# A change to a kernel

A Trainium2 kernel in raw Bass. Each change is traced through the code before it is run; then its result is given, and at the end why.

## The inputs

From the reference program:

~~~python
D_MODEL = 1024
BATCH = 1
SEQ = 256
DEPTH = 2
N_A_LAYERS = DEPTH // 2
N_B_LAYERS = DEPTH - N_A_LAYERS
D_RNN = D_MODEL
LRU_BLOCKS = 4
LRU_BLOCK_W = D_RNN // LRU_BLOCKS
CONV_W = 4
LRU_C = 8.0
N_HEADS = 8
HEAD_DIM = D_MODEL // N_HEADS
ROT_DIM = HEAD_DIM // 4
ROPE_THETA = 500000.0
MOBA_BLOCK = 256
MOBA_TOPK = 3
Q_CHUNK = 64
N_EXPERTS = 64
N_GROUPS = 8
TOPK_GROUPS = 4
TOPK_EXPERTS = 8
D_EXPERT = 256
D_SHARED = 256
ROUTED_SCALE = 2.5
MOE_ROW_BLOCK = 256
PLE_DIM = 256
DN_ALPHA = (2 * DEPTH) ** 0.25
DN_BETA = (8 * DEPTH) ** -0.25
LN_EPS = 1e-5
kernel_name = 'yoco_rglru_moba_moe_deepnorm'
~~~

The reference program's inputs, by name, type and shape:

~~~text
x: float32 [1, 256, 1024]
p: float32 [2, 1, 256, 256]
ln_g: float32 [2, 2, 1024]
ln_b: float32 [2, 2, 1024]
a_w_in: float32 [1, 1024, 2048]
a_b_in: float32 [1, 2048]
a_conv_w: float32 [1, 4, 1024]
a_conv_b: float32 [1, 1024]
a_gate_a_w: float32 [1, 4, 256, 256]
a_gate_a_b: float32 [1, 4, 256]
a_gate_i_w: float32 [1, 4, 256, 256]
a_gate_i_b: float32 [1, 4, 256]
a_lambda: float32 [1, 1024]
a_w_out: float32 [1, 1024, 1024]
kv_ln_g: float32 [1024]
kv_ln_b: float32 [1024]
w_kv: float32 [1024, 2048]
b_w_q: float32 [1, 1024, 1024]
b_w_o: float32 [1, 1024, 1024]
router_w: float32 [2, 1024, 64]
router_b: float32 [2, 64]
exp_w_gate: float32 [2, 64, 1024, 256]
exp_w_up: float32 [2, 64, 1024, 256]
exp_w_down: float32 [2, 64, 256, 1024]
sh_w_gate: float32 [2, 1024, 256]
sh_w_up: float32 [2, 1024, 256]
sh_w_down: float32 [2, 256, 1024]
ple_w: float32 [2, 256, 1024]
ple_gate_w: float32 [2, 1024, 1024]
~~~

## The kernel

This version passes the check below. Parts that the changes do not touch are left out, as marked.

~~~python
from contextlib import ExitStack
import numpy as np
import concourse.bass as bass
from concourse import mybir
F32 = mybir.dt.float32
F32R = mybir.dt.float32r
BF16 = mybir.dt.bfloat16
I32 = mybir.dt.int32
ALU = mybir.AluOpType
ACT = mybir.ActivationFunctionType
AX_X = mybir.AxisListType.X
P = 128
D = 1024
KC = D // P
T = 256
TC = T // P
HALF = 512
NH, DH = 8, 128
ROT = DH // 4
HR = ROT // 2
NE, NG, EPG = 64, 8, 8
TOPG, TOPE = 4, 8
DE = 256
FC = DE // P
ROUTED_SCALE = 2.5
PLE = 256
LAYERS = 2
ALPHA = float((2 * LAYERS) ** 0.25)
LN_EPS = 1e-5
KV_NORM = 2
LRU_C = 8.0
SCALE = float(DH) ** -0.5
CAP = 64
NJ = T // CAP
OVER = 32
NCOL = NJ * NE + 1
NOBLK = NJ * NE
TABLE = NE + OVER + 8
NITER_MIN = NE // 4
NITER_MAX = (NE + OVER) // 4
AWAY = 1000.0
UNIT = 2048
NUNITS = 18
EXPERT = 3 * UNIT
GU = KC * 2 * DE
C_ID, C_IOTA, C_ROPE = 0, P, P + CAP
C_QM = C_ROPE + TC * 2 * ROT
C_LT = C_QM + (NJ - 1) * NE
C_KK = C_LT + NG * NG
C_S1 = C_KK + 8
C_N = C_S1 + 1
V_BIN, V_CW, V_CB, V_GA, V_GI, V_LAM, V_KG, V_KB, V_N = 0, 16, 48, 56, 64, 72, 80, 88, 96
def build(nc, xt_d, x_d, pt_d, cst_d, cstb_d, chan_d, rows_d, tab_d, win_d, gates_d, wout_d, shared_d,
          router_d, experts_d, ple_d, pgate_d, wkv_d, wq_d, wo_d, out_d):
    ctx = ExitStack()
    with ctx:
        def sb(name, shape, dt=F32):
            return ctx.enter_context(nc.sbuf_tensor(name, shape, dt))
        def sem(name):
            return ctx.enter_context(nc.semaphore(name))
# ... lines 61 to 63 left out
        R = sb("scratch", [P, 3, KC, T])
        z_at, lnp_at, scratch_at = (base + i * TC * D * 4 for i in range(3))
        def split(name, shape, offset):
            return nc.alloc_sbuf_tensor_at(name, shape, F32R, offset=offset)
        W = sb("weights", [P, NUNITS, UNIT])
# ... lines 69 to 89 left out
        def cut(n):
            at[0] += n
            assert at[0] <= 3 * KC * T
            return flat[:, at[0] - n:at[0]]
        def cut_split(name, shape):
            n = int(np.prod(shape[1:]))
            at[0] += n
            return split(name, shape, scratch_at + (at[0] - n) * 4)
# ... lines 98 to 100 left out
        oh = cut_split("onehot", [P, TC, 2 * P])
        ohw = cut(TC * P).rearrange("p (c s) -> p c s", c=TC)
        sg = cut(DE)
        hh = cut(DE)
        hT = cut(DE).rearrange("p (f s) -> p f s", f=FC)
        ohT = cut_split("onehot_T", [P, T])
        y_hi = cut_split("y_hi", [P, D])
        y_lo = cut_split("y_lo", [P, D])
        wslot = sb("slot_weight", [P, 1])
        routw = flat[:, 4 * D:5 * D].rearrange("p (k e) -> p k e", k=KC)
        rt = flat[:, 5 * D:6 * D].rearrange("p (a c e) -> p a c e", a=8, c=TC)
        shT = R2[:, D:D + TC * DE].rearrange("p (f c s) -> p f c s", f=FC, c=TC)
        rankt = sb("rankt", [P, TC, NCOL])
        wgtt = sb("wgtt", [P, TC, NCOL])
        score, choice, cm, mrep, selm, w8 = (rt[:, i] for i in range(6))
        cmp2 = rt[:, 6:8]
# ... lines 117 to 132 left out
        PS = ctx.enter_context(nc.psum_tensor("ps", [P, 8, HALF], F32))
        ident = cst[:, C_ID:C_ID + P]
        iota = cst[:, C_IOTA:C_IOTA + CAP]
        small = sem("small_loaded")
        xt_in = sem("xT_loaded")
# ... lines 138 to 145 left out
        def S(name):
            if name not in names:
                names[name] = sem(name)
            return names[name]
        loaded_at, loads_of = {}, [0] * NUNITS
        def planned(name, u):
            loads_of[u] += 16
            loaded_at[name] = (u, loads_of[u])
            return u
        def E(s):
            return W[:, 3 * s:3 * s + 3, :].rearrange("p a n -> p (a n)")
# ... lines 157 to 183 left out
        def unit(name):
            return W[:, loaded_at[name][0], :]
        def kmajor(name):
            return unit(name).rearrange("p (k n) -> p k n", k=2)
        def arrived(eng, name):
            u, n = loaded_at[name]
            eng.wait_ge(unit_sem[u], n)
        def link(eng, s, counter, ins):
            counter[0] += 1
            ins.then_inc(s, 1)
            eng.wait_ge(s, counter[0])
        block = ctx.enter_context(nc.Block())
        @block.sync
        def _(sp):
            def load(name, src):
                sp.dma_start(unit(name), src).then_inc(unit_sem[loaded_at[name][0]], 16)
            def expert(L, s, e):
                sp.dma_start(E(s)[:, 0:GU], experts_d[L, e, :, 0:GU]).then_inc(S(f"gu{s // 2}_loaded_{L}"), 16)
                sp.dma_start(E(s)[:, GU:EXPERT], experts_d[L, e, :, GU:EXPERT]).then_inc(S(f"down{s // 2}_loaded_{L}"), 16)
# ... lines 203 to 219 left out
            expert(0, 1, 1)
            for i, u in enumerate(("sh2_0", "pg0_0", "pg1_0", "pg2_0")):
                sp.wait_ge(S("yb_mm"), 2 * i + 2)
                load(u, shared_d[0, 2] if i == 0 else pgate_d[0, i - 1])
# ... lines 224 to 226 left out
            def expert_loop(L):
                sp.wait_ge(S("table"), 1 * L + 1)
                n = sp.value_load(tab[0:1, L, 0, TABLE - 1:TABLE], min_val=NITER_MIN, max_val=NITER_MAX)
                with sp.Fori(1, n) as i:
                    for b in range(2):
                        es = [sp.value_load(tab[0:1, L, 1, bass.ds(i * 4 + 2 * b + s, 1)], min_val=0, max_val=NE - 1)
                              for s in range(2)]
                        sp.wait_ge(S(f"gu_mm_{L}"), i * 2 + (b - 1))
                        for s in range(2):
                            sp.dma_start(E(2 * b + s)[:, 0:GU],
                                         experts_d[L, bass.ds(es[s], 1), :, 0:GU].rearrange("a p n -> (a p) n")
                                         ).then_inc(S(f"gu{b}_loaded_{L}"), 16)
                        sp.wait_ge(S(f"down_mm_{L}"), i * 4 + (2 * b - 2))
                        for s in range(2):
                            sp.dma_start(E(2 * b + s)[:, GU:EXPERT],
                                         experts_d[L, bass.ds(es[s], 1), :, GU:EXPERT].rearrange("a p n -> (a p) n")
                                         ).then_inc(S(f"down{b}_loaded_{L}"), 16)
                last = sp.value_load(tab[0:1, L, 0, TABLE - 2:TABLE - 1], min_val=NITER_MIN - 1, max_val=NITER_MAX - 1)
                return n, last
            sp.wait_ge(S("shared_gu_mm"), TC)
            load("pg3_0", pgate_d[0, 3])
            load("ple_0", ple_d[0])
            sp.wait_ge(S("shared_down_mm"), 1)
            load("wk0", wkv_d[0, 0])
            n, last = expert_loop(0)
            sp.wait_ge(S("down_mm_0"), last * 4 + 2)
            for i in range(1, 4):
                load(f"wk{i}", wkv_d[0, i])
# ... lines 255 to 281 left out
            for c in range(TC):
                for h in range(2):
                    sp.wait_ge(S("x_out"), 4 + 2 * c + h + 1)
                    sp.dma_start(out_d[0, P * c:P * c + P, HALF * h:HALF * h + HALF],
                                 x_res[:, c, HALF * h:HALF * h + HALF]).then_inc(out_s, 16)
            sp.wait_ge(out_s, 16 * TC * 2)
        @block.tensor
        def _(pe):
            def mm(out, lhsT, rhs, first, last, shared_bank=False):
                return nc.tensor.matmul(out, lhsT, rhs, start=first, stop=last, skip_group_check=shared_bank)
            def bank(b, n=HALF):
                return PS[:, b, 0:n]
            pe.wait_ge(xt_in, 16)
            for b in range(KC):
# ... lines 296 to 300 left out
                for k in range(KC):
                    m = mm(bank(4 + b % 4, T), w[:, b % 2, k, :], xT[:, k, :], k == 0, k == KC - 1)
                m.then_inc(S("xb_mm"), 1)
            def gates(b):
# ... lines 305 to 311 left out
                for g in range(2):
                    w = unit(f"gates{g}").rearrange("p (n c d) -> p n c d", n=4, c=2)
                    for cc in range(2):
                        m = mm(PS[:, b % 4, g * T:g * T + T], w[:, n, cc, dc * P:dc * P + P],
                               xc[:, 2 * n + cc, :], cc == 0, cc == 1)
                m.then_inc(S("gate_mm"), 1)
            def y_block(b):
                if b % 2 == 0:
                    arrived(pe, f"win{4 + b // 2}")
                if b < 4:
                    pe.wait_ge(S("xb_out"), KC - 3 + b)
                else:
                    pe.wait_ge(S("gelu"), b - 3)
                w = unit(f"win{4 + b // 2}").rearrange("p (b k c) -> p b k c", b=2, k=KC)
                for k in range(KC):
                    m = mm(bank(4 + b % 4, T), w[:, b % 2, k, :], xT[:, k, :], k == 0, k == KC - 1)
                m.then_inc(S("yb_mm"), 1)
            for b in range(6):
# ... lines 330 to 334 left out
                y_block(b)
            pe.wait_ge(S("gate_out"), 2 * KC)
            for i in range(4):
                arrived(pe, f"wout{i}")
            pe.wait_ge(S("hy"), 1)
            for c in range(TC):
                for h in range(2):
                    for k in range(KC):
                        m = mm(bank(2 * c + h), yv[:, k, c * P:c * P + P],
                               kmajor(f"wout{k // 2}")[:, k % 2, h * HALF:h * HALF + HALF], k == 0, k == KC - 1)
                    m.then_inc(S("mix_mm"), 1)
            def transposes(src):
                for q in range(4):
                    for kk in range(2):
                        for c in range(TC):
                            k = 2 * q + kk
                            m = nc.tensor.transpose(PS[:, 4 + q, (2 * kk + c) * P:(2 * kk + c + 1) * P],
                                                    src[:, c, k * P:k * P + P], ident)
                    m.then_inc(S("xT_mm"), 1)
            def moe(L):
                pe.wait_ge(S("x1_out"), 4 * L + 2 * TC)
                transposes(x_res)
                for q in range(4):
                    pe.wait_ge(S("xT_out"), 4 * 3 * L + q + 1)
                pe.wait_ge(S("router_loaded"), 16 * (L + 1))
                for c in range(TC):
                    for k in range(KC):
                        m = mm(PS[:, 4, c * P:c * P + P], xT[:, k, c * P:c * P + P], routw[:, k, :], k == 0, k == KC - 1)
                m.then_inc(S("logit_mm"), 1)
                arrived(pe, f"sh0_{L}")
                arrived(pe, f"sh1_{L}")
                for c in range(TC):
                    for k in range(KC):
                        u = unit(f"sh{k // 4}_{L}").rearrange("p (k n) -> p k n", k=4)
                        m = mm(bank(5 + c), xT[:, k, c * P:c * P + P], u[:, k % 4, :], k == 0, k == KC - 1)
                    m.then_inc(S("shared_gu_mm"), 1)
                pe.wait_ge(S("picked"), 1 * L + 1)
                for c in range(TC):
                    for cc in range(c + 1):
                        mm(PS[:, 7, c * NE:c * NE + NE], upper_b if cc == c else ones_b, selb[:, cc, :],
                           cc == 0, cc == c)
                for cc in range(TC):
                    m = mm(PS[:, 7, TC * NE:TC * NE + NE], ones_b, selb[:, cc, :], cc == 0, cc == TC - 1)
                m.then_inc(S("rank_mm"), 1)
                pe.wait_ge(S("scored"), 1 * L + 1)
                for c in range(TC):
                    pe.wait_ge(S("shared_h"), 2 * L + c + 1)
                    for f in range(FC):
                        m = nc.tensor.transpose(PS[:, 4, (f * TC + c) * P:(f * TC + c + 1) * P],
                                                (sg, hh)[c][:, f * P:f * P + P], ident)
                    m.then_inc(S("shared_t_mm"), 1)
                pe.wait_ge(S("shared_t_out"), 1 * L + 1)
                arrived(pe, f"sh2_{L}")
                for c in range(TC):
                    for h in range(2):
                        for f in range(FC):
                            m = mm(bank(2 * c + h), shT[:, f, c, :],
                                   kmajor(f"sh2_{L}")[:, f, h * HALF:h * HALF + HALF], f == 0, False, True)
                m.then_inc(S("shared_down_mm"), 1)
                pe.wait_ge(S("over"), 1 * L + 1)
                mm(PS[0:1, 7, 256:256 + OVER], ovs[0:OVER, 0:1], ident[0:OVER, 0:OVER], True, True
                   ).then_inc(S("over_mm"), 1)
                def gather(q, bank_no):
                    for kk in range(2):
                        k = 2 * q + kk
                        for j, part in enumerate((x_hi, x_lo)):
                            for c in range(TC):
                                m = mm(PS[:, bank_no, kk * 2 * P:(kk + 1) * 2 * P], part[:, c, k * P:k * P + P],
                                       oh[:, c, :], j == 0 and c == 0, j == 1 and c == TC - 1)
                    m.then_inc(S(f"gather_mm_{L}"), 1)
                def scatter(last):
                    for c in range(TC):
                        for j, part in enumerate((y_hi, y_lo)):
                            for h in range(2):
                                m = mm(bank(2 * c + h), ohT[:, c * P:c * P + P], part[:, h * HALF:h * HALF + HALF],
                                       False, last and j == 1, True)
                    m.then_inc(S(f"scatter_mm_{L}"), 1)
                pe.wait_ge(S("x_split"), 2 * L + 2)
                pe.wait_ge(S(f"onehot_{L}"), 1)
                pe.wait_ge(S("table"), L + 1)
                for q in range(4):
                    gather(q, 4 + q)
                pe.sem_inc(S(f"turn_mm_{L}"), 1)
                n = pe.value_load(tab[0:1, L, 0, TABLE - 1:TABLE], min_val=NITER_MIN, max_val=NITER_MAX)
                with pe.Fori(0, n) as i:
                    for b in range(2):
                        g = i * 2 + b
                        pe.wait_ge(S(f"gu{b}_loaded_{L}"), i * 32 + 32)
                        if b == 0:
                            pe.wait_ge(S(f"gathered_{L}"), i * 4 + 4)
                        pe.wait_ge(S(f"hidden_{L}"), g + 1)
                        for k in range(KC):
                            for s in range(2):
                                m = mm(PS[s * CAP:s * CAP + CAP, 6, :], xg[:, k, b * P + s * CAP:b * P + s * CAP + CAP],
                                       E(2 * b + s)[:, k * 2 * DE:(k + 1) * 2 * DE], k == 0, k == KC - 1, True)
                        m.then_inc(S(f"gu_mm_{L}"), 1)
                        pe.wait_ge(S(f"y_out_{L}"), g * 2 + 2)
                        if b == 1:
                            pe.wait_ge(S(f"onehot_{L}"), i + 2)
                            gather(0, 4)
                            gather(1, 5)
                        pe.wait_ge(S(f"turned_{L}"), g + 1)
                        scatter(False)
                        if b == 1:
                            for q in (2, 3):
                                pe.wait_ge(S(f"gathered_{L}"), i * 4 + (3 + q))
                                gather(q, 2 + q)
                        pe.wait_ge(S(f"hidden_{L}"), g + 2)
                        for f in range(FC):
                            nc.tensor.transpose(PS[:, 7, f * P:f * P + P], hh[:, f * P:f * P + P], ident)
                        for c in range(TC):
                            m = nc.tensor.transpose(PS[:, 7, (2 + c) * P:(3 + c) * P], ohw[:, c, :], ident)
                        m.then_inc(S(f"turn_mm_{L}"), 1)
                        pe.wait_ge(S(f"down{b}_loaded_{L}"), i * 32 + 32)
                        pe.wait_ge(S(f"hidT_{L}"), g + 1)
                        if b == 1:
                            pe.wait_ge(S(f"gathered_{L}"), i * 4 + 8)
                        for h in range(2):
                            for f in range(FC):
                                for s in range(2):
                                    m = mm(PS[s * CAP:s * CAP + CAP, 4 + h, :], hT[:, f, s * CAP:s * CAP + CAP],
                                           E(2 * b + s)[:, GU + f * D + h * HALF:GU + f * D + h * HALF + HALF],
                                           f == 0, f == FC - 1, True)
                            m.then_inc(S(f"down_mm_{L}"), 1)
                pe.wait_ge(S(f"y_out_{L}"), n * 4 + 2)
                pe.wait_ge(S(f"turned_{L}"), n * 2 + 1)
                scatter(True)
            def ple(L):
                arrived(pe, f"ple_{L}")
                if L:
                    pe.wait_ge(S("ple_in_1"), 16)
                pe.wait_ge(S("moe_read"), 1 * L + 1)
                for t in range(TC * 2):
                    c, h = t // 2, t % 2
                    for k in range(2):
                        m = mm(bank(t), ptk[:, k, c * P:c * P + P],
                               kmajor(f"ple_{L}")[:, k, h * HALF:h * HALF + HALF], k == 0, k == 1)
                m.then_inc(S("ple_mm"), 1)
                pe.wait_ge(S("x2_out"), 4 * L + 2 * TC)
                transposes(x_res)
                for q in range(4):
                    pe.wait_ge(S("xT_out"), 4 * (3 * L + 1) + q + 1)
                    arrived(pe, f"pg{q}_{L}")
                for t in range(TC * 2):
                    c, h = t // 2, t % 2
                    for k in range(KC):
                        m = mm(bank(4 + t), xT[:, k, c * P:c * P + P],
                               kmajor(f"pg{k // 2}_{L}")[:, k % 2, h * HALF:h * HALF + HALF], k == 0, k == KC - 1)
                    m.then_inc(S("pgate_mm"), 1)
            moe(0)
            ple(0)
            pe.wait_ge(S("x_out"), TC * 2)
            transposes(x_res)
            pe.wait_ge(S("norm_z"), TC * (KV_NORM + 1))
            for q in range(4):
                for kk in range(2):
                    for c in range(TC):
                        k = 2 * q + kk
                        m = nc.tensor.transpose(PS[:, q, (2 * kk + c) * P:(2 * kk + c + 1) * P],
                                                z[:, c, k * P:k * P + P], ident)
                m.then_inc(S("hT_mm"), 1)
            for k in range(KC):
                pe.wait_ge(S("hT_out"), k + 1)
            def project(lhs, name, done, banks_free):
                for i in range(4):
                    arrived(pe, f"{name}{i}")
                for t in range(TC * 2):
                    c, h = t // 2, t % 2
                    if banks_free:
                        pe.wait_ge(S(banks_free), t + 1)
                    for k in range(KC):
                        m = mm(bank(4 + t), lhs[:, k, c * P:c * P + P],
                               kmajor(f"{name}{k // 2}")[:, k % 2, h * HALF:h * HALF + HALF], k == 0, k == KC - 1)
                    m.then_inc(S(done), 1)
            def head_transposes():
                for q in range(4):
                    for kk in range(2):
                        for c in range(TC):
                            m = nc.tensor.transpose(PS[:, q, (2 * kk + c) * P:(2 * kk + c + 1) * P],
                                                    tokm[:, c, (2 * q + kk) * P:(2 * q + kk + 1) * P], ident)
                    m.then_inc(S("heads_mm"), 1)
            for q in range(4):
                pe.wait_ge(S("xT_out"), 4 * 2 + q + 1)
            project(hkT, "wk", "k_mm", None)
            project(hkT, "wv", "v_mm", "k_rope")
            head_transposes()
            project(xT, "wq", "q_mm", "v_out")
            pe.wait_ge(S("q_rope"), 4)
            for q in range(4):
                pe.wait_ge(S("heads_out"), q + 1)
            head_transposes()
            for q in range(4):
                pe.wait_ge(S("heads_out"), 4 + q + 1)
            def head_scores(h):
                b = 4 + h % 2
                if h >= 2:
                    pe.wait_ge(S("exped"), h - 1)
                mm(PS[:, b, 0:P], qT[:, h, 0:P], kT[:, h, 0:P], True, False, True)
                mm(PS[:, b, 0:P], ident_b, causal_b, False, True, True)
                mm(PS[:, b, P:3 * P], qT[:, h, P:T], kT[:, h, :], True, False, True)
                mm(PS[:, b, 2 * P:3 * P], ident_b, causal_b, False, True, True).then_inc(S("score_mm"), 1)
            def head_turn(h):
                b = 6 + h % 2
                pe.wait_ge(S("probs"), h + 1)
                if h >= 2:
                    pe.wait_ge(S("probT_out"), h - 1)
                for j in range(3):
                    m = nc.tensor.transpose(PS[:, b, j * P:j * P + P], prob[:, h % 2, j * P:j * P + P], ident)
                m.then_inc(S("probT_mm"), 1)
            def head_values(h):
                b, o = (h // 2) % 2, (h % 2) * T
                pe.wait_ge(S("probT_out"), h + 1)
                if h >= 4 and h % 2 == 0:
                    pe.wait_ge(S("oT_out"), h // 2 - 1)
                mm(PS[:, b, o:o + T], vt[:, 0, h * P:h * P + P], prT[:, h % 2, 0:T], True, False, True)
                mm(PS[:, b, o + P:o + T], vt[:, 1, h * P:h * P + P], prT[:, h % 2, T:3 * P], False, True, True
                   ).then_inc(S("value_mm"), 1)
            for i in range(NH + 2):
# ... lines 553 to 561 left out
            for c in range(TC):
                for h in range(2):
                    for k in range(KC):
                        m = mm(bank(2 * c + h), oT[:, k, c * P:c * P + P],
                               kmajor(f"wo{k // 2}")[:, k % 2, h * HALF:h * HALF + HALF], k == 0, k == KC - 1)
                    m.then_inc(S("mix_mm"), 1)
            moe(1)
            ple(1)
        @block.scalar
        def _(act):
            def a(out, in_, f, **kw):
                return nc.scalar.activation(out, in_, f, **kw)
# ... lines 574 to 578 left out
            def load_norm(n):
                act.dma_start(lnp[:, :, :], rows_d[2 * n * D:2 * (n + 1) * D].rearrange("(a l e) -> a l e", a=1, l=2)
                              .broadcast_to([P, 2, D])).then_inc(S("norm_loaded"), 16)
# ... lines 582 to 611 left out
            def norm(q):
                for c in range(TC):
                    act.wait_ge(S("norm_var"), TC * q + c + 1)
                    a(lnv[:, c, 0:1], mv[:, c, 1:2], ACT.Sqrt, bias=eps[:, 0:1]).then_inc(S("norm_sd"), 1)
                    act.wait_ge(S("norm_rstd"), TC * q + c + 1)
                    a(z[:, c, :], (x_res if q == KV_NORM else z)[:, c, :], ACT.Identity, scale=lnv[:, c, 1:2],
                      bias=lnv[:, c, 2:3]).then_inc(S("norm_z"), 1)
            def even_banks(dst, name, n, first_bank=4):
                for q in (0, 2):
                    act.wait_ge(S(f"{name}_mm"), 4 * n + q + 1)
                    if q:
                        act.wait_ge(S(f"{name}_out"), 4 * n + q)
                    a(dst[:, 2 * q:2 * q + 2, :].rearrange("p k t -> p (k t)"), PS[:, first_bank + q, :], ACT.Copy
                      ).then_inc(S(f"{name}_out"), 1)
            def moe(L):
# ... lines 627 to 633 left out
                for c in range(TC):
                    act.wait_ge(S("shared_gu_mm"), 2 * L + c + 1)
                    a((sg, hh)[c], PS[:, 5 + c, 0:DE], ACT.Silu).then_inc(S("shared_silu"), 1)
                def gathered(q, bank_no):
                    a(xg[:, 2 * q:2 * q + 2, :].rearrange("p k s -> p (k s)"), PS[:, bank_no, :], ACT.Copy
                      ).then_inc(S(f"gathered_{L}"), 1)
# ... lines 640 to 644 left out
                with act.Fori(0, n) as i:
                    for b in range(2):
                        g = i * 2 + b
                        act.wait_ge(S(f"gu_mm_{L}"), g + 1)
                        act.wait_ge(S(f"hidden_{L}"), g + 1)
                        a(sg, PS[:, 6, 0:DE], ACT.Silu).then_inc(S(f"silu_{L}"), 1)
                        if b == 1:
                            for q in range(4):
# ... lines 653 to 655 left out
                        for h in range(2):
                            act.wait_ge(S(f"down_mm_{L}"), g * 2 + h + 1)
                            a(y_hi[:, h * HALF:h * HALF + HALF], PS[:, 4 + h, :], ACT.Copy, scale=wslot[:, 0:1]
                              ).then_inc(S(f"y_hi_{L}"), 1)
                load_norm(2 * L + 1)
            def ple(L):
                norm(3 * L + 1)
                even_banks(xT, "xT", 3 * L + 1)
                if L == 0:
                    load_norm(2)
                    act.wait_ge(S("ple_mm"), 1)
                    act.dma_start(ptk[:, :, :], pt_d[:, 1]).then_inc(S("ple_in_1"), 16)
                for t in range(TC * 2):
                    act.wait_ge(S("pgate_mm"), 4 * L + t + 1)
                    a(z[:, t // 2, (t % 2) * HALF:(t % 2) * HALF + HALF], PS[:, 4 + t, :], ACT.Sigmoid
                      ).then_inc(S("pgate"), 1)
            moe(0)
# ... lines 673 to 679 left out
            def copy_heads(done, mm_done):
                for t in range(TC * 2):
                    act.wait_ge(S(mm_done), t + 1)
                    a(tokm[:, t // 2, (t % 2) * HALF:(t % 2) * HALF + HALF], PS[:, 4 + t, :], ACT.Copy
                      ).then_inc(S(done), 1)
            act.wait_ge(S("hT_mm"), 4)
            copy_heads("k_copied", "k_mm")
            for t in range(TC * 2):
                act.wait_ge(S("v_mm"), t + 1)
                a(vt[:, t // 2, (t % 2) * HALF:(t % 2) * HALF + HALF], PS[:, 4 + t, :], ACT.Copy
                  ).then_inc(S("v_out"), 1)
            even_banks(kT, "heads", 0, 0)
# ... lines 692 to 694 left out
            def turned(h):
                act.wait_ge(S("probT_mm"), h + 1)
                if h >= 2:
                    act.wait_ge(S("value_mm"), h - 1)
                a(prT[:, h % 2, :], PS[:, 6 + h % 2, 0:3 * P], ACT.Copy).then_inc(S("probT_out"), 1)
            def heads_done(j):
                act.wait_ge(S("value_mm"), 2 * j + 2)
                a(oT[:, 2 * j:2 * j + 2, :].rearrange("p k t -> p (k t)"), PS[:, j % 2, :], ACT.Copy
                  ).then_inc(S("oT_out"), 1)
            for i in range(NH + 3):
# ... lines 705 to 712 left out
                if 1 <= i <= NH:
                    turned(i - 1)
                if i >= 3 and i % 2 == 1:
                    heads_done((i - 3) // 2)
            act.dma_start(routw, router_d).then_inc(S("router_loaded"), 16)
# ... lines 718 to 720 left out
        def _(pool):
            nc.gpsimd.memset(pads[:, :, 0:3], 0.0).then_inc(S("pads0"), 1)
            nc.gpsimd.memset(eps[:, :], LN_EPS).then_inc(S("pads0"), 1)
            nc.gpsimd.memset(onesr[:, :], 1.0).then_inc(S("pads0"), 1)
            nc.gpsimd.memset(rankt[:, :, NOBLK:NCOL], -AWAY).then_inc(S("pads0"), 1)
            nc.gpsimd.memset(wgtt[:, :, NOBLK:NCOL], 0.0).then_inc(S("pads0"), 1)
            pool.wait_ge(S("pads0"), 5)
            nc.gpsimd.memset(ovs[:, 2:4], 0.0).then_inc(zero_ok, 1)
            def moe(L):
                pool.wait_ge(S("x_split"), 2 * L + 1)
                nc.gpsimd.tensor_tensor(x_lo[:, :, :], x_res[:, :, :], x_hi[:, :, :].bitcast(F32), ALU.subtract
                                        ).then_inc(S("x_split"), 1)
                pool.wait_ge(S("table"), L + 1)
                for part in (y_hi, y_lo):
                    nc.gpsimd.memset(part[:, :].bitcast(F32), 0.0).then_inc(S(f"y_out_{L}"), 1)
                nc.gpsimd.memset(ohT[:, :].bitcast(F32), 0.0).then_inc(S(f"turned_{L}"), 1)
            moe(0)
            moe(1)
        @block.vector
        def _(dve):
            count = [0]
            def step(ins):
                link(dve, chain, count, ins)
# ... lines 744 to 791 left out
            def norm_stats(c, src):
                for h in range(2):
                    ins = v.bn_stats(stats[:, c, h, :], src[:, c, h * HALF:h * HALF + HALF])
                step(ins)
                v.bn_aggr(mv[:, c, :], stats[:, c, :, :].rearrange("p a b -> p (a b)")).then_inc(S("norm_var"), 1)
            def norm_scale(q, c):
                dve.wait_ge(S("norm_sd"), TC * q + c + 1)
                step(v.reciprocal(lnv[:, c, 1:2], lnv[:, c, 0:1]))
                v.scalar_tensor_tensor(lnv[:, c, 2:3], mv[:, c, 0:1], -1.0, lnv[:, c, 1:2], ALU.mult, ALU.mult
                                       ).then_inc(S("norm_rstd"), 1)
            def norm_gain(q, n, out):
                dve.wait_ge(S("norm_loaded"), 16 * (n + 1))
                for c in range(TC):
                    dve.wait_ge(S("norm_z"), TC * q + c + 1)
                    for h in range(2):
                        hs = slice(h * HALF, h * HALF + HALF)
                        v.tensor_tensor(x_res[:, c, hs], z[:, c, hs], lnp[:, 0, hs], ALU.mult).then_inc(chain, 1)
                        count[0] += 1
                    for h in range(2):
                        hs = slice(h * HALF, h * HALF + HALF)
                        dve.wait_ge(chain, count[0] - 1 + h)
                        v.tensor_tensor(x_res[:, c, hs], x_res[:, c, hs], lnp[:, 1, hs], ALU.add).then_inc(S(out), 1)
            def residual(c, h):
                hs = slice(h * HALF, h * HALF + HALF)
                return v.scalar_tensor_tensor(z[:, c, hs], x_res[:, c, hs], ALPHA, PS[:, 2 * c + h, :], ALU.mult, ALU.add)
            def norm1(L):
                for c in range(TC):
                    for h in range(2):
                        dve.wait_ge(S("mix_mm"), 4 * L + 2 * c + h + 1 if L else 4)
                        ins = residual(c, h)
                    step(ins)
                    norm_stats(c, z)
                for c in range(TC):
                    norm_scale(3 * L, c)
                norm_gain(3 * L, 2 * L, "x1_out")
            def odd_banks(dst, name, n, first_bank=4):
                for q in (1, 3):
                    dve.wait_ge(S(f"{name}_mm"), 4 * n + q + 1)
                    dve.wait_ge(S(f"{name}_out"), 4 * n + q)
                    v.tensor_copy(dst[:, 2 * q:2 * q + 2, :].rearrange("p k t -> p (k t)"), PS[:, first_bank + q, :]
                                  ).then_inc(S(f"{name}_out"), 1)
            def moe(L):
# ... lines 834 to 843 left out
                for c in range(TC):
                    mine = gs[:, c, :].unsqueeze(2).broadcast_to([P, NG, NG])
                    other = gs[:, c, :].unsqueeze(1).broadcast_to([P, NG, NG])
                    v.tensor_tensor(cmp2[:, 0, c, :].rearrange("p (a b) -> p a b", a=NG), other, mine, ALU.is_gt)
                    ins = v.tensor_tensor(cmp2[:, 1, c, :].rearrange("p (a b) -> p a b", a=NG), other, mine, ALU.is_equal)
                step(ins)
                step(v.tensor_tensor(cmp2[:, 1], cmp2[:, 1], cst[:, C_LT:C_LT + NE].unsqueeze(1).broadcast_to([P, TC, NE]),
# ... lines 851 to 861 left out
                for c in range(TC):
                    ins = v.max(top8[:, c, :], cm[:, c, :])
                step(ins)
                for c in range(TC):
                    ins = v.match_replace(mrep[:, c, :], top8[:, c, :], cm[:, c, :], -3e38)
                step(ins)
                step(v.tensor_tensor(selm, mrep, cm, ALU.not_equal))
                v.tensor_copy(selb[:, :, :], selm).then_inc(S("picked"), 1)
                step(v.tensor_tensor(w8, selm, score, ALU.mult))
                step(v.tensor_reduce(wsum[:, :, 0:1].rearrange("p c o -> p (c o)"), w8, AX_X, ALU.add))
                step(v.reciprocal(wsum[:, :, 1], wsum[:, :, 0]))
                for c in range(TC):
                    ins = v.tensor_scalar(w8[:, c, :], w8[:, c, :], wsum[:, c, 1:2], ROUTED_SCALE, ALU.mult, ALU.mult)
                step(ins)
                for c in range(TC):
                    ins = v.tensor_copy(wgtt[:, c, 0:NOBLK].rearrange("p (j e) -> p j e", j=NJ),
                                        w8[:, c, :].unsqueeze(1).broadcast_to([P, NJ, NE]))
                step(ins)
                for c in range(TC):
                    dve.wait_ge(S("shared_silu"), 2 * L + c + 1)
                    hid = (sg, hh)[c]
                    v.tensor_tensor(hid, hid, PS[:, 5 + c, DE:2 * DE], ALU.mult).then_inc(S("shared_h"), 1)
                dve.wait_ge(S("rank_mm"), 1 * L + 1)
                for j in range(1, NJ):
                    ins = v.tensor_scalar(ovr[:, 0, (j - 1) * NE:j * NE], PS[:, 7, TC * NE:TC * NE + NE],
                                          CAP * j + 0.5, None, ALU.is_gt)
                step(v.scalar_tensor_tensor(mrep, PS[:, 7, 0:TC * NE].rearrange("p (c e) -> p c e", c=TC), AWAY, selm,
                                            ALU.add, ALU.mult))
                for j in range(NJ):
                    v.tensor_scalar(rankt[:, :, j * NE:(j + 1) * NE], mrep, -AWAY - CAP * j, None, ALU.add)
                step(v.tensor_tensor_scan(ovr[:, 1, :], onesr[:, :], ovr[:, 0, :], 0.0, ALU.mult, ALU.add))
                step(v.scalar_tensor_tensor(ovr[:, 2, :], ovr[:, 1, :], cst[:, C_S1:C_S1 + 1], ovr[:, 0, :],
                                            ALU.is_equal, ALU.mult))
                step(v.scalar_tensor_tensor(ovr[:, 2, :], ovr[:, 2, :], 1.0, cst[:, C_QM:C_QM + (NJ - 1) * NE],
                                            ALU.mult, ALU.mult, accum_out=ovs[:, 0:1]))
                v.tensor_scalar(cm[:, 0, 0:8], cst[:, C_KK:C_KK + 8], ovr[:, 1, (NJ - 1) * NE - 1:(NJ - 1) * NE], None,
                                ALU.is_lt).then_inc(S("over"), 1)
                dve.wait_ge(S("over"), 1 * L + 1)
                step(v.tensor_reduce(ovs[:, 1:2], cm[:, 0, 0:8], AX_X, ALU.add))
                v.tensor_scalar(tab[0:1, L, 0, TABLE - 1:TABLE], ovs[0:1, 1:2], float(NITER_MIN), None, ALU.add)
                v.tensor_scalar(tab[0:1, L, 0, TABLE - 2:TABLE - 1], ovs[0:1, 1:2], float(NITER_MIN - 1), None, ALU.add)
                dve.wait_ge(S("shared_t_mm"), 2 * L + TC)
                v.tensor_copy(shT.rearrange("p f c s -> p (f c s)"), PS[:, 4, :]).then_inc(S("shared_t_out"), 1)
                dve.wait_ge(S("over_mm"), 1 * L + 1)
                step(v.tensor_scalar(tab[0:1, L, 0, NE:NE + OVER], PS[0:1, 7, 256:256 + OVER], float(NOBLK), None, ALU.add))
                v.tensor_scalar(tab[0:1, L, 1, NE:NE + OVER], tab[0:1, L, 0, NE:NE + OVER], NE - 1, None,
                                ALU.bitwise_and).then_inc(S("table"), 1)
                def onehot(cols):
                    for s in range(4):
                        for c in range(TC):
                            ins = v.tensor_scalar(oh[:, c, s * CAP:s * CAP + CAP], iota, rankt[:, c, bass.ds(cols[s], 1)],
                                                  None, ALU.is_equal)
                    ins.then_inc(S(f"onehot_{L}"), 1)
                onehot(range(4))
                dve.sem_inc(S(f"hidden_{L}"), 1)
                dve.wait_ge(S("table"), 1 * L + 1)
                n = dve.value_load(tab[0:1, L, 0, TABLE - 1:TABLE], min_val=NITER_MIN, max_val=NITER_MAX)
                def column(at):
                    return dve.value_load(tab[0:1, L, 0, bass.ds(at, 1)], min_val=0, max_val=NOBLK)
                with dve.Fori(0, n) as i:
                    for b in range(2):
                        g = i * 2 + b
                        if b == 0:
                            cols = [column(i * 4 + (4 + s)) for s in range(4)]
                            dve.wait_ge(S(f"gather_mm_{L}"), i * 4 + 4)
                            onehot(cols)
                        cols = [column(i * 4 + (2 * b + s)) for s in range(2)]
                        dve.wait_ge(S(f"turn_mm_{L}"), g + 1)
                        for s in range(2):
                            for c in range(TC):
                                v.tensor_scalar(ohw[:, c, s * CAP:s * CAP + CAP], iota, rankt[:, c, bass.ds(cols[s], 1)],
                                                wgtt[:, c, bass.ds(cols[s], 1)], ALU.is_equal, ALU.mult)
                        dve.wait_ge(S(f"silu_{L}"), g + 1)
                        v.tensor_tensor(hh, sg, PS[:, 6, DE:2 * DE], ALU.mult).then_inc(S(f"hidden_{L}"), 1)
                        dve.wait_ge(S(f"turn_mm_{L}"), g + 2)
                        v.tensor_copy(hT.rearrange("p f s -> p (f s)"), PS[:, 7, 0:DE]).then_inc(S(f"hidT_{L}"), 1)
                        v.tensor_reduce(wslot[:, 0:1], PS[:, 7, DE:DE + T], AX_X, ALU.max)
                        v.tensor_scalar(ohT[:, :], PS[:, 7, DE:DE + T], 0.0, None, ALU.is_gt
                                        ).then_inc(S(f"turned_{L}"), 1)
                        for h in range(2):
                            hs = slice(h * HALF, h * HALF + HALF)
                            dve.wait_ge(S(f"y_hi_{L}"), g * 2 + h + 1)
                            v.scalar_tensor_tensor(y_lo[:, hs], PS[:, 4 + h, :], wslot[:, 0:1], y_hi[:, hs].bitcast(F32),
                                                   ALU.mult, ALU.subtract).then_inc(S(f"y_out_{L}"), 1)
                return n
            def ple(L, n):
                norm2(L, n)
                odd_banks(xT, "xT", 3 * L + 1)
                for t in range(TC * 2):
                    c, hs = t // 2, slice((t % 2) * HALF, (t % 2) * HALF + HALF)
                    dve.wait_ge(S("pgate"), 4 * L + t + 1)
                    step(v.tensor_tensor(z[:, c, hs], z[:, c, hs], PS[:, t, :], ALU.mult))
                    v.tensor_tensor(x_res[:, c, hs], x_res[:, c, hs], z[:, c, hs], ALU.add).then_inc(S("x_out"), 1)
            def norm2(L, n):
                dve.wait_ge(S(f"scatter_mm_{L}"), n * 2 + 1)
                for c in range(TC):
                    for h in range(2):
                        ins = residual(c, h)
                ins.then_inc(S("moe_read"), 1)
                dve.wait_ge(S("moe_read"), L + 1)
                for c in range(TC):
                    norm_stats(c, z)
                for c in range(TC):
                    norm_scale(3 * L + 1, c)
                norm_gain(3 * L + 1, 2 * L + 1, "x2_out")
            dve.wait_ge(x_in, 16)
            n = moe(0)
            ple(0, n)
            dve.wait_ge(S("x_out"), TC * 2)
            for c in range(TC):
                norm_stats(c, x_res)
            for c in range(TC):
                norm_scale(KV_NORM, c)
            odd_banks(xT, "xT", 2)
            def rope(copied, done):
                for t in range(TC * 2):
                    c, hs = t // 2, slice((t % 2) * HALF, (t % 2) * HALF + HALF)
                    src = PS[:, 4 + t, :].rearrange("p (h d) -> p h d", d=DH)
                    dst = tokm[:, c, hs].rearrange("p (h d) -> p h d", d=DH)
                    tb = cst[:, C_ROPE + c * 2 * ROT:C_ROPE + (c + 1) * 2 * ROT]
                    cc = tb[:, 0:ROT].unsqueeze(1).broadcast_to([P, 4, ROT])
                    s_neg = tb[:, ROT:ROT + HR].unsqueeze(1).broadcast_to([P, 4, HR])
                    s_pos = tb[:, ROT + HR:2 * ROT].unsqueeze(1).broadcast_to([P, 4, HR])
                    if t:
                        dve.wait_ge(S(done), t)
                    dve.wait_ge(S(copied), t + 1)
                    v.tensor_tensor(ropet[:, 0], src[:, :, 0:ROT], cc, ALU.mult)
                    v.tensor_tensor(ropet[:, 1, :, 0:HR], src[:, :, HR:ROT], s_neg, ALU.mult)
                    step(v.tensor_tensor(ropet[:, 1, :, HR:ROT], src[:, :, 0:HR], s_pos, ALU.mult))
                    v.tensor_tensor(dst[:, :, 0:ROT], ropet[:, 0], ropet[:, 1], ALU.add).then_inc(S(done), 1)
            rope("k_copied", "k_rope")
            odd_banks(kT, "heads", 0, 0)
            rope("q_copied", "q_rope")
            odd_banks(qT, "heads", 1, 0)
            def probs(h):
                dve.wait_ge(S("exped"), h + 1)
                step(v.reciprocal(mxs[:, h, :, 3], mxs[:, h, :, 2]))
                v.tensor_scalar(prob[:, h % 2, 0:P], prob[:, h % 2, 0:P], mxs[:, h, 0, 3:4], None, ALU.mult)
                v.tensor_scalar(prob[:, h % 2, P:3 * P], prob[:, h % 2, P:3 * P], mxs[:, h, 1, 3:4], None, ALU.mult
                                ).then_inc(S("probs"), 1)
            for i in range(NH + 1):
                if i < NH:
                    dve.wait_ge(S("score_mm"), i + 1)
                    v.tensor_reduce(mxs[:, i, 0, 0:1], PS[:, 4 + i % 2, 0:P], AX_X, ALU.max)
                    step(v.tensor_reduce(mxs[:, i, 1, 0:1], PS[:, 4 + i % 2, P:3 * P], AX_X, ALU.max))
                    v.tensor_scalar(mxs[:, i, :, 1], mxs[:, i, :, 0], -SCALE, None, ALU.mult).then_inc(S("negmax"), 1)
                if i >= 1:
                    probs(i - 1)
            n = moe(1)
            ple(1, n)
def constants():
    c = np.zeros((P, C_N), np.float32)
    p = np.arange(P)
    c[:, C_ID:C_ID + P] = np.eye(P)
    c[:, C_IOTA:C_IOTA + CAP] = np.arange(CAP)
    inv = np.float32(500000.0) ** (-np.arange(0, ROT, 2, dtype=np.float32) / np.float32(ROT))
    ang = np.arange(T, dtype=np.float32)[:, None] * inv[None, :]
    cos, sin = np.cos(ang), np.sin(ang)
    rope = np.concatenate([cos, cos, -sin, sin], axis=1).reshape(TC, P, 2 * ROT).transpose(1, 0, 2)
    c[:, C_ROPE:C_ROPE + TC * 2 * ROT] = rope.reshape(P, -1)
    c[:, C_QM:C_QM + (NJ - 1) * NE] = np.arange(NE, NJ * NE) - NOBLK
    g = np.arange(NG)
    c[:, C_LT:C_LT + NG * NG] = (g[None, :] < g[:, None]).reshape(-1)
    c[:, C_KK:C_KK + 8] = 4 * np.arange(8)
    c[:, C_S1] = 1 + p
# ... lines 1027 to 1031 left out
def kernel(x, p, ln_g, ln_b, a_w_in, a_b_in, a_conv_w, a_conv_b, a_gate_a_w, a_gate_a_b, a_gate_i_w,
# ... lines 1033 to 1036 left out
    def chunks(w):
        w = np.asarray(w)
        return w.reshape(-1, P, w.shape[-1]).transpose(1, 0, 2)
    def units(w):
        return chunks(w).reshape(P, -1, UNIT).transpose(1, 0, 2)
    def channels(*vs):
        return np.concatenate([np.asarray(v).reshape(-1, P).T for v in vs], axis=1)
    def tokens(a):
        return chunks(a)
# ... lines 1046 to 1050 left out
    experts = np.empty((LAYERS, NE, P, EXPERT), np.float32)
    gu = experts[..., :GU].reshape(LAYERS, NE, P, KC, 2, DE)
    gu[..., 0, :] = wg.reshape(LAYERS, NE, KC, P, DE).transpose(0, 1, 3, 2, 4)
    gu[..., 1, :] = wu.reshape(LAYERS, NE, KC, P, DE).transpose(0, 1, 3, 2, 4)
    experts[..., GU:].reshape(LAYERS, NE, P, FC, D)[...] = wd.reshape(LAYERS, NE, FC, P, D).transpose(0, 1, 3, 2, 4)
    shared = np.stack([np.concatenate([
# ... lines 1057 to 1075 left out
    }
    nc = bacc.Bacc("TRN2", target_bir_lowering=False, num_devices=1, dynamic_dma_scratch_size=1024)
    arrays, args = {}, []
    for name, v in feeds.items():
        v = np.ascontiguousarray(v)
        arrays[f"in_{name}"] = v
        args.append(nc.dram_tensor(f"in_{name}", v.shape, mybir.dt.from_np(v.dtype), kind="ExternalInput").ap())
    args.append(nc.dram_tensor("out", (1, T, D), F32, kind="ExternalOutput").ap())
# ... lines 1084 to 1087 left out
~~~

## The check

Each version is built for the chip and then run in the instruction-level simulator with its race detector on. The run must end, and the outputs must be finite and agree with the reference within bounds. A version can fail by a data race, a semaphore race, a deadlock, NaN or inf, wrong values, a read of memory that it has not written, or a refusal by the build. The simulator fills memory that was never written with NaN and refuses most reads of bytes that still belong to an earlier tile.

## Change 1, to the kernel above

~~~diff
--- before.py
+++ after.py
@@ -402,12 +402,11 @@
                                 m = mm(PS[:, bank_no, kk * 2 * P:(kk + 1) * 2 * P], part[:, c, k * P:k * P + P],
                                        oh[:, c, :], j == 0 and c == 0, j == 1 and c == TC - 1)
                     m.then_inc(S(f"gather_mm_{L}"), 1)
-                def scatter(last):
-                    for c in range(TC):
-                        for j, part in enumerate((y_hi, y_lo)):
-                            for h in range(2):
-                                m = mm(bank(2 * c + h), ohT[:, c * P:c * P + P], part[:, h * HALF:h * HALF + HALF],
-                                       False, last and j == 1, True)
+                def scatter(c, last):
+                    for j, part in enumerate((y_hi, y_lo)):
+                        for h in range(2):
+                            m = mm(bank(2 * c + h), ohT[:, c * P:c * P + P], part[:, h * HALF:h * HALF + HALF],
+                                   False, last and j == 1, True)
                     m.then_inc(S(f"scatter_mm_{L}"), 1)
                 pe.wait_ge(S("x_split"), 2 * L + 2)
                 pe.wait_ge(S(f"onehot_{L}"), 1)
@@ -434,14 +433,17 @@
                             gather(0, 4)
                             gather(1, 5)
                         pe.wait_ge(S(f"turned_{L}"), g + 1)
-                        scatter(False)
+                        scatter(0, False)
                         if b == 1:
                             for q in (2, 3):
                                 pe.wait_ge(S(f"gathered_{L}"), i * 4 + (3 + q))
                                 gather(q, 2 + q)
                         pe.wait_ge(S(f"hidden_{L}"), g + 2)
                         for f in range(FC):
-                            nc.tensor.transpose(PS[:, 7, f * P:f * P + P], hh[:, f * P:f * P + P], ident)
+                            m = nc.tensor.transpose(PS[:, 6, f * P:f * P + P], hh[:, f * P:f * P + P], ident)
+                        m.then_inc(S(f"turn_h_{L}"), 1)
+                        scatter(1, False)
+                        pe.wait_ge(S(f"weighted_{L}"), g + 1)
                         for c in range(TC):
                             m = nc.tensor.transpose(PS[:, 7, (2 + c) * P:(3 + c) * P], ohw[:, c, :], ident)
                         m.then_inc(S(f"turn_mm_{L}"), 1)
@@ -458,7 +460,8 @@
                             m.then_inc(S(f"down_mm_{L}"), 1)
                 pe.wait_ge(S(f"y_out_{L}"), n * 4 + 2)
                 pe.wait_ge(S(f"turned_{L}"), n * 2 + 1)
-                scatter(True)
+                for c in range(TC):
+                    scatter(c, True)
             def ple(L):
                 arrived(pe, f"ple_{L}")
                 if L:
@@ -929,12 +932,15 @@
                         dve.wait_ge(S(f"turn_mm_{L}"), g + 1)
                         for s in range(2):
                             for c in range(TC):
-                                v.tensor_scalar(ohw[:, c, s * CAP:s * CAP + CAP], iota, rankt[:, c, bass.ds(cols[s], 1)],
-                                                wgtt[:, c, bass.ds(cols[s], 1)], ALU.is_equal, ALU.mult)
+                                ins = v.tensor_scalar(ohw[:, c, s * CAP:s * CAP + CAP], iota,
+                                                      rankt[:, c, bass.ds(cols[s], 1)],
+                                                      wgtt[:, c, bass.ds(cols[s], 1)], ALU.is_equal, ALU.mult)
+                        ins.then_inc(S(f"weighted_{L}"), 1)
                         dve.wait_ge(S(f"silu_{L}"), g + 1)
                         v.tensor_tensor(hh, sg, PS[:, 6, DE:2 * DE], ALU.mult).then_inc(S(f"hidden_{L}"), 1)
+                        dve.wait_ge(S(f"turn_h_{L}"), g + 1)
+                        v.tensor_copy(hT.rearrange("p f s -> p (f s)"), PS[:, 6, 0:DE]).then_inc(S(f"hidT_{L}"), 1)
                         dve.wait_ge(S(f"turn_mm_{L}"), g + 2)
-                        v.tensor_copy(hT.rearrange("p f s -> p (f s)"), PS[:, 7, 0:DE]).then_inc(S(f"hidT_{L}"), 1)
                         v.tensor_reduce(wslot[:, 0:1], PS[:, 7, DE:DE + T], AX_X, ALU.max)
                         v.tensor_scalar(ohT[:, :], PS[:, 7, DE:DE + T], 0.0, None, ALU.is_gt
                                         ).then_inc(S(f"turned_{L}"), 1)
@@ -953,7 +959,7 @@
                     step(v.tensor_tensor(z[:, c, hs], z[:, c, hs], PS[:, t, :], ALU.mult))
                     v.tensor_tensor(x_res[:, c, hs], x_res[:, c, hs], z[:, c, hs], ALU.add).then_inc(S("x_out"), 1)
             def norm2(L, n):
-                dve.wait_ge(S(f"scatter_mm_{L}"), n * 2 + 1)
+                dve.wait_ge(S(f"scatter_mm_{L}"), n * 4 + 2)
                 for c in range(TC):
                     for h in range(2):
                         ins = residual(c, h)
~~~

### Trace

1. Hunks in order.
- PE `scatter(c, last)`: one token chunk per call, banks `2c`, `2c+1`; `scatter_mm_L` now rises once per chunk.
- PE loop: `scatter(0, False)` at the old place; the `hh` transposes move from bank 7 to `PS[:, 6, 0:256]` with new semaphore `turn_h_L`; `scatter(1, False)` follows them; new wait `weighted_L >= g+1` before the `ohw` transposes into bank 7.
- PE tail: two `scatter(c, True)` calls.
- DVE loop: last `ohw` write increments new `weighted_L`; `hT` copy reads `PS[:, 6, 0:DE]` behind `turn_h_L >= g+1`; the `turn_mm_L >= g+2` wait now follows that copy.
- `norm2`: waits `scatter_mm_L >= n*4+2`.

2. `scatter_mm_L` count. The loop has 2n values of g, two increments each, 4n; the tail adds 2. With n = 16 the total is 66, and `n * 4 + 2` = 66. The old form `n * 2 + 1` matched one increment per call over 2n+1 calls. The wait is met only by the last increment, and only PE increments it. No other printed line waits on it; parts of the scalar `moe` are left out. The Trainium skill, "TensorE: Matmul & The Clock Gate", states that matmuls start and end in program order, so 66 covers all scatter writes before `residual` reads banks 0 to 3.

3. Accumulation in banks 0 to 3. Every scatter matmul has `first=False`, and the groups were opened by the shared down matmuls with `f == 0`. Each bank still receives y_hi then y_lo per g, and `last and j == 1` gives each bank one stop in the tail. The transposes between `scatter(0)` and `scatter(1)` go to bank 6, so the written-bits of banks 2 and 3 are untouched. The sums are unchanged.

4. Reads of `scatter(1, False)`: `ohT[:, P:2P]`, `y_hi`, `y_lo` from trip g-1. The waits `y_out_L >= g*2+2` and `turned_L >= g+1` stand earlier on PE in the same trip. At g = 0 these are the three GpSimd memsets (y_out 2, turned 1); at g = 31, y_out 64 and turned 32. The reads are ordered after their writers.

5. Can a later writer overtake the delayed `scatter(1)`? `ohT` is rewritten by DVE behind `turn_mm_L >= g+2`; that increment sits on the last `ohw` transpose, after `scatter(1)` on PE. `turn_mm_L` starts at 1 from `pe.sem_inc`, so trip 0 makes it 2 = g+2. `y_hi` is rewritten by ACT behind `down_mm_L >= g*2+h+1`, later still on PE. `y_lo` is rewritten behind `y_hi_L`, which follows `down_mm_L`. All three overwrites come after the read.

6. Bank 6, PE transposes against earlier readers. The readers of trip g are the Silu on `PS[:, 6, 0:DE]` and the DVE multiply on `PS[:, 6, DE:2*DE]`. PE waits `hidden_L >= g+2`. `hidden_L` starts at 1 from `dve.sem_inc`, and the multiply of trip g makes it g+2 (2 at g = 0, 33 at g = 31). The multiply waited `silu_L >= g+1`, so both readers are complete. The same wait covers the `hh` input.

7. Bank 6, the `hT` copy. It waits `turn_h_L >= g+1`, raised on the second transpose, one increment per trip from one engine: 1 at g = 0, 32 at g = 31. Columns 0:256 are both freshly written, f = 0 and f = 1. Shape [128, 256] fp32, one PSUM input on VectorE, as legal as the bank 7 form. While it reads, PE writes banks 2, 3 and 7 only. Can the next trip's gate/up matmuls into bank 6 land during the copy? `hidden_L >= g+2` would not stop them, but `pe.wait_ge(S(f"hidT_{L}"), g + 1)` stands before the down matmuls of trip g, hence before trip g+1 starts. The next Silu waits `gu_mm_L >= g+2`, later again. That line closes bank 6.

8. Written-bits of bank 6. The next gate/up group uses `k == 0` as start for both `s`, on partitions 0:64 and 64:128, separate quadrants, all 512 columns. Whatever the transposes left is overwritten. The prologue `gather(2, 6)` is read out before `gathered_L >= 4`, unchanged; in-loop gathers use banks 4 and 5 only (`2 + q` for q = 2, 3).

9. `hT` overwrite against the down matmuls of trip g-1: the copy waits `turn_h_L >= g+1`, raised after them on PE. `hh` overwrite in trip g+1 comes after DVE passed `turn_h_L >= g+1` and follows `silu_L >= g+2`, so the transposes have read it.

10. Bank 7 and `ohw`. The `ohw` transposes wait `weighted_L >= g+1`, raised on the last of four DVE writes; "PSUM — Partial Sum Buffer" states the VectorE queue is strict FIFO, and the four writes are disjoint. The old cover, `hidden_L >= g+2`, raised later on DVE, also remains. `ohw` rewrite waits `turn_mm_L >= g+1`, as before. Previous bank 7 readers, the reduce and `is_gt` of trip g-1, end with `turned_L` = g+1, waited on earlier in the trip. Their own read still stands behind `turn_mm_L >= g+2`.

11. `wslot`. The reduce carries no semaphore. ACT reads it as `scale` behind `down_mm_L`, which formerly followed `hidT_L`, raised before the reduce in both versions. Old order: copy, reduce, `is_gt` issued together behind `turn_mm >= g+2`. The ACT read chain is `hidT_L` → down matmuls → `down_mm_L` → `y_hi`. No printed link in it includes the reduce or `turned_L` of trip g, in either version. The printed ACT loop omits lines 653 to 655, just before the `y_hi` loop, so a wait there cannot be confirmed or excluded.

12. Does the change alter that edge? Before: reduce comes after the instruction raising `hidT_L`. After: the same, with one wait between. The ordering relation between reduce and ACT read is neither added to nor removed from; no wait on that path was dropped. The reduce now needs `turn_mm_L >= g+2`, raised before the down matmuls on PE, so it can still issue before them. In the other direction, the reduce of trip g overwriting `wslot` follows DVE's wait `y_hi_L >= (g-1)*2+2` and `turn_mm_L`, unchanged. Whatever ordered the read lies on lines the diff leaves alone.

13. Deadlock, trip 0: PE gu → ACT silu → DVE `ohw` (turn_mm 1 present), multiply (hidden 2) → PE transposes (turn_h 1) → DVE copy (hidT 1); PE scatter(1), weighted 1 already raised, turn_mm 2 → DVE reduce. `weighted_L` is raised before `hidden_L` on DVE, so PE never blocks there. At b = 1 the gather waits precede and are unchanged. No cycle.

14. Resources: four new semaphores; the total cannot be formed from the printed lines. No SBUF or PSUM growth.

15. Weighing. The counts agree, and no certain fault appears. The riskiest new access is the `hT` copy from bank 6 against the next gate/up matmuls, closed by `pe.wait_ge(S(f"hidT_{L}"), g + 1)`. The residual doubt is the `wslot` read on ACT, whose ordering the diff does not touch. The forecast is a pass.

Verdict before the run: it passes the check (chance of passing: 82 in 100).

### Result

The version passed the check. It also gave the right result on a Trainium2 chip.

## Why change 1 passed

A near version failed with a data race:

~~~text
PsumBankConflict: PSUM bank conflict (core 0): DVE READ(ps) and the earlier PE WRITE(ps) both use PSUM bank 7, partitions 0-31, and nothing orders them: the earlier instruction is PE instruction #318 and engine DVE is only synchronized with PE instructions through #312.
Prior Instruction I-858 :  PE Matmult out=[dt.float32@ps_set+3968:[[4096, 128], [1, 128]]] in=[dt.float32@cst_set:[[585, 128], [1, 128]], dt.float32@scratch_set+2688:[[6144, 128], [1, 128]]] start_tensor_calc=True stop_tensor_calc=True is_transpose=True tile_size=(128, 128) tile_position=(0, 0)  update:S[turn_mm_0]++1
[cut]
~~~

From that version to this one:

~~~diff
--- before.py
+++ after.py
@@ -441,5 +441,5 @@
                         pe.wait_ge(S(f"hidden_{L}"), g + 2)
                         for f in range(FC):
-                            m = nc.tensor.transpose(PS[:, 7, f * P:f * P + P], hh[:, f * P:f * P + P], ident)
+                            m = nc.tensor.transpose(PS[:, 6, f * P:f * P + P], hh[:, f * P:f * P + P], ident)
                         m.then_inc(S(f"turn_h_{L}"), 1)
                         scatter(1, False)
@@ -940,5 +940,5 @@
                         v.tensor_tensor(hh, sg, PS[:, 6, DE:2 * DE], ALU.mult).then_inc(S(f"hidden_{L}"), 1)
                         dve.wait_ge(S(f"turn_h_{L}"), g + 1)
-                        v.tensor_copy(hT.rearrange("p f s -> p (f s)"), PS[:, 7, 0:DE]).then_inc(S(f"hidT_{L}"), 1)
+                        v.tensor_copy(hT.rearrange("p f s -> p (f s)"), PS[:, 6, 0:DE]).then_inc(S(f"hidT_{L}"), 1)
                         dve.wait_ge(S(f"turn_mm_{L}"), g + 2)
                         v.tensor_reduce(wslot[:, 0:1], PS[:, 7, DE:DE + T], AX_X, ALU.max)
~~~

The weak place is the `hT` copy, which now runs behind `turn_h_{L} >= g + 1` alone, ahead of `turn_mm_{L} >= g + 2`. It can overlap the `ohw` transposes into `PS[:, 7, (2 + c) * P:(3 + c) * P]`. The Trainium skill, "PSUM — Partial Sum Buffer", states that two engines on one bank and quadrant collide even at disjoint columns; the message applies the same rule.

The near version kept the `hh` transposes and the copy in `PS[:, 7, 0:DE]`. I-858 increments `turn_mm_0` and writes offset 3968 = 7·512 + 384, which is the `c = 1` `ohw` transpose. The reader is synchronized through #312; four `scatter(1, False)` matmuls and two transposes lead to #318. The DVE read is likely the `hT` copy. In the kernel before the change the copy stood behind `turn_mm_{L} >= g + 2`.

Moving both lines to bank 6 removes the overlap. Bank 6 is closed on both sides: `hidden_{L} >= g + 2` puts the transposes after the Silu and the multiply, and `hidT_{L} >= g + 1` puts the next gate/up matmuls after the copy. The remaining bank 7 reads still follow `turn_mm_{L} >= g + 2`. The chip run agreed.

The trace in hindsight. Steps 6 and 7 decided it: `hidden_{L} >= g + 2` and `hidT_{L} >= g + 1` close bank 6, and step 7 saw PE writing bank 7 during the copy. Step 14 holds in "four new semaphores": `turn_h_{L}` and `weighted_{L}` are each made once per layer, over two layers; the total stays unformed, as the step says. Steps 11 and 12 left the `wslot` ordering on left-out lines 653 to 655 and on the diff not touching it; the race detector raised nothing there, which settles that doubt for the check. Step 2 also noted left-out scalar lines.

To carry over. When a PSUM read is moved ahead of the wait that used to cover it, list every TensorE write that can now overlap it and compare by bank and quadrant, not by columns. If the data moves to another bank, find the waits that order it against that bank's earlier readers and next writer.
